# A change to a kernel

A Trainium2 kernel in raw Bass. Each change is traced through the code before it is run; then its result is given, and at the end why.

## The inputs

From the reference program:

~~~python
D_MODEL = 1024
BATCH = 1
SEQ = 512
DEPTH = 1
CHUNK = 64
D_MIX = D_MODEL
SSD_HEADS = 8
SSD_HEAD_DIM = 64
SSD_INNER = SSD_HEADS * SSD_HEAD_DIM
SSD_GROUPS = 2
SSD_STATE = 128
CONV_WIDTH = 4
SSD_CONV_DIM = SSD_INNER + 2 * SSD_GROUPS * SSD_STATE
ATT_HEADS = 8
ATT_HEAD_DIM = 64
ATT_INNER = ATT_HEADS * ATT_HEAD_DIM
Q_BLOCK = 128
N_EXPERT_GROUPS = 4
EXPERTS_PER_GROUP = 4
N_EXPERTS = N_EXPERT_GROUPS * EXPERTS_PER_GROUP
TOP_K = 2
D_FF_EXPERT = 512
DEEPNORM_ALPHA = (2.0 * DEPTH) ** 0.25
DEEPNORM_BETA = (8.0 * DEPTH) ** -0.25
LN_EPS = 1e-5
RMS_EPS = 1e-5
IN_SIZES = (SSD_INNER, SSD_CONV_DIM, SSD_HEADS, ATT_INNER, ATT_INNER, ATT_INNER, ATT_HEADS)
D_IN_PROJ = SSD_INNER + SSD_CONV_DIM + SSD_HEADS + 3 * ATT_INNER + ATT_HEADS
DEPTH_2 = 2
N_MIXERS = 2
N_ATTN_LAYERS = (DEPTH_2 + 1) // 2
N_RWKV_LAYERS = DEPTH_2 // 2
DA_HEADS = 8
DA_HEAD_DIM = D_MODEL // (2 * DA_HEADS)
DA_QBLOCK = 128
RW_HEAD = 64
RW_HEADS = D_MODEL // RW_HEAD
RW_GN_EPS = 64e-5
def setup_inputs(seed=0):
    out = dict(first_inputs(seed))
    for name, value in second_inputs(seed + 1).items():
        if name != "x":
            out[name + "_2"] = value
    return out
def setup_inputs(seed=0):
    import zlib
    import numpy as np
    out = dict(_drawn_inputs(seed))
    spreads = {}
    factors = {'conv_b': 3.993,
     'router_group_b': 5.462,
     'router_expert_b': 5.397,
     'attn_subln_g_2': 6.278,
     'rw_w1_2': 8.0,
     'rw_w2_2': 8.0,
     'rw_a0_2': 5.613,
     'rw_k_k_2': 8.0,
     'rw_k_a_2': 8.0,
     'rw_lnx_g_2': 22.646,
     'rw_lnx_b_2': 23.475,
     'moe_rg_b_2': 6.131,
     'moe_re_b_2': 6.286}
    for name, (base, spread) in spreads.items():
        noise = np.random.default_rng([zlib.crc32(name.encode()), seed]).standard_normal(out[name].shape)
        drawn = base * np.exp(spread * noise) if base else spread * noise
        out[name] = __import__('jax').numpy.asarray(drawn.astype(out[name].dtype))
    for name, factor in factors.items():
        out[name] = (out[name] * factor).astype(out[name].dtype)
    return out
~~~

## The kernel

This version passes the check below. Parts that the changes do not touch are left out, as marked.

~~~python
from contextlib import ExitStack
import numpy as np
import concourse.bass as bass
from concourse import mybir
F32 = mybir.dt.float32
I32 = mybir.dt.int32
U32 = mybir.dt.uint32
ALU = mybir.AluOpType
ACT = mybir.ActivationFunctionType
AX = mybir.AxisListType.X
P = 128
T = 512
D = 1024
NT = T // P
NK = D // P
CH = 512
SLOTS = 6
# ... lines 18 to 24 left out
HEADS = 8
HD = 64
# ... lines 27 to 35 left out
DA_HEADS = 8
RC = 64
NC_R = T // RC
# ... lines 39 to 43 left out
        self.sem = sem
        self.total = 0
    def take(self, n):
        base = self.total
        self.total += n
        return base
# ... lines 50 to 56 left out
def build(nc, a, out, stop=None):
    ctx = ExitStack()
    with ctx:
        def sb(name, cols, dt=F32):
            return ctx.enter_context(nc.sbuf_tensor(name, [P, cols], dt))
        def signal(name):
            return Signal(ctx.enter_context(nc.semaphore(name)))
        ring = sb("ring", SLOTS * NK * CH)
        x_tok = sb("x_tok", NT * D)[:, :].rearrange("p (j d) -> p j d", j=NT)
        xt_mem = sb("xt_mem", NK * T)
        xT = xt_mem[:, :].rearrange("p (k t) -> p k t", k=NK)
        arena = sb("arena", 16448)
# ... lines 69 to 71 left out
        ps = ctx.enter_context(nc.psum_tensor("ps", [P, 8, 512], F32))
# ... lines 73 to 77 left out
        ident, mask_qk, upto, before, ones, low_ts, low_st, upto_st = (const(n) for n in range(8))
# ... lines 79 to 91 left out
        def slot(n):
            return ring[:, n * NK * CH:(n + 1) * NK * CH]
# ... lines 94 to 103 left out
        mm = signal("matmuls_done")
        tr = signal("transposes_done")
        ev = signal("act_evacuated")
# ... lines 107 to 120 left out
        act_b = signal("act_b_done")
        dve_a = signal("dve_a_done")
        dve_b = signal("dve_b_done")
        dve_c = signal("dve_c_done")
# ... lines 125 to 133 left out
        def load_chunk(eng, n):
            eng.dma_start(slot(n % SLOTS), stream[n]).then_inc(arrived[n % SLOTS].sem, 16)
        def wait_chunk(eng, n):
            eng.wait_ge(arrived[n % SLOTS].sem, 16 * (n // SLOTS + 1))
        def expert_src(l, e, kind):
            return a[f"experts{l}"][bass.ds(e, 1), kind, :, :].rearrange("e p n -> p (e n)")
        def load_expert_chunk(eng, l, e, kind, n):
            eng.dma_start(slot(n % SLOTS), expert_src(l, e, kind)).then_inc(arrived[n % SLOTS].sem, 16)
        used = {}
        def stream_mixer(sp, first, last):
            for n in range(first, last):
                if n - SLOTS in used:
                    sp.wait_ge(*used[n - SLOTS])
                if stream[n] is not None:
                    load_chunk(sp, n)
                else:
                    l = max(i for i in range(3) if moe_at[i] <= n)
                    load_expert_chunk(sp, l, (n - moe_at[l]) // 3, (n - moe_at[l]) % 3, n)
        def transpose_stage(src, dst):
            t0 = tr.take(NK)
            with nc.Block() as block:
                @block.tensor
                def _(pe):
                    for k in range(NK):
                        for j in range(NT):
                            ins = pe.transpose(ps[:, k, j * P:(j + 1) * P], src(j, k), ident)
                        ins.then_inc(tr.sem, 1)
                @block.scalar
                def _(act):
                    for k in range(0, NK, 2):
                        act.wait_ge(tr.sem, t0 + k + 1)
                        act.activation(dst[:, k, :], ps[:, k, :], ACT.Copy)
                @block.vector
                def _(dve):
                    for k in range(1, NK, 2):
                        dve.wait_ge(tr.sem, t0 + k + 1)
                        dve.tensor_copy(dst[:, k, :], ps[:, k, :])
# ... lines 171 to 175 left out
        def tail_bases():
            return {"alpha": act_a.take(NT), "stat": stat.take(NT), "sq": sq.take(NT), "scales": scaled.take(NT), "normed": ln_done.take(NT),
                    "turned": tr.take(2 * NT), "taken": act_b.take(2 * NT), "rows": [r.take(32) for r in rows_in]}
        def gather_rows(pool, y1, y2, slots_i):
            for j in range(NT):
                for n, y in enumerate((y1, y2)):
# ... lines 182 to 184 left out
        def alpha_rows(act, alpha):
            act.preload_act_table(ACT.Sqrt)
            for j in range(NT):
                act.activation(x_tok[:, j, :], x_tok[:, j, :], ACT.Copy, scale=alpha).then_inc(act_a.sem, 1)
        def update_rows(dve, link, j, n0, y1, y2, w1, w2):
            xj, mv = x_tok[:, j, :], mean_var[:, j, :]
# ... lines 191 to 194 left out
            for c in range(2):
                ins = dve.bn_stats(sums[:, j % 2, 6 * c:6 * c + 6], x_tok[:, j, c * CH:(c + 1) * CH])
            link(ins)
            dve.bn_aggr(mv[:, 0:2], sums[:, j % 2, :]).then_inc(stat.sem, 1)
            dve.wait_ge(sq.sem, n0["sq"] + j + 1)
            link(dve.reciprocal(mv[:, 3:4], mv[:, 2:3]))
            dve.tensor_scalar(mv[:, 1:2], mv[:, 0:1], mv[:, 3:4], -1.0, ALU.mult, ALU.mult).then_inc(scaled.sem, 1)
        def norm_rows(act, j, n0):
            mv = mean_var[:, j, :]
            act.wait_ge(stat.sem, n0["stat"] + j + 1)
            act.activation(mv[:, 2:3], mv[:, 1:2], ACT.Sqrt, bias=eps_ln).then_inc(sq.sem, 1)
            act.wait_ge(scaled.sem, n0["scales"] + j + 1)
            act.activation(x_tok[:, j, :], x_tok[:, j, :], ACT.Identity, bias=mv[:, 1:2], scale=mv[:, 3:4]).then_inc(ln_done.sem, 1)
# ... lines 208 to 225 stand in the diff
            xj = x_tok[:, j, :]
            link(dve.tensor_tensor(xj, xj, g_row, ALU.mult))
            return dve.tensor_tensor(xj, xj, b_row, ALU.add)
        def load_norm_rows(pool, g_src, b_src):
            pool.dma_start(g_row, g_src.partition_broadcast(P)).then_inc(loaded.sem, 16)
            pool.dma_start(b_row, b_src.partition_broadcast(P)).then_inc(loaded.sem, 16)
        def load_norm_cols(pool, g_src, b_src):
            with nc.allow_non_contiguous_dma("one value per partition"):
                pool.dma_start(g_col, g_src.rearrange("(k p) -> p k", p=P)).then_inc(loaded.sem, 16)
                pool.dma_start(b_col, b_src.rearrange("(k p) -> p k", p=P)).then_inc(loaded.sem, 16)
        g_col, b_col = small[:, 8:16], small[:, 16:24]
        R_PAD = 96
        router_area = arena[:, 2 * NK * T:2 * NK * T + (3 * NK + 5) * R_PAD]
# ... lines 239 to 244 left out
        def load_router(pool, l):
            NR, wr, brow = router_at(l)
            def load(dst, src):
                pool.dma_start(dst, src).then_inc(router_in.sem, 16)
# ... lines 249 to 262 left out
        wsmall = view(arena, 4128, NK, 64)
        brow = rows[0:1, 0:T]
        param_rows = view(arena, 12320, P)
        param_cols = small[:, 32:92]
        sign, bgate = small[0:64, 92:93], small[0:64, 93:94]
        def start_stage():
            l0, z0 = x_loaded.take(16), consts.take(1)
            with nc.Block() as block:
                @block.sync
                def _(sp):
                    sp.dma_start(x_tok, a["x"][0].rearrange("(j p) d -> p j d", p=P)).then_inc(x_loaded.sem, 16)
                    stream_mixer(sp, 0, 1)
                    sp.wait_ge(x_loaded.sem, l0 + 16)
                @block.scalar
                def _(act):
                    def load(dst, src):
                        act.dma_start(dst, src).then_inc(mixer_params.sem, 16)
# ... lines 280 to 293 left out
                def _(pool):
# ... lines 295 to 303 left out
                    for m, v in ((ident, 0.0), (mask_qk, 0.0), (upto, 1.0), (before, 1.0), (ones, 1.0),
# ... lines 305 to 342 left out
        EARLY_HEADS = 3
# ... lines 344 to 362 left out
        def in_proj_stage():
# ... lines 364 to 370 left out
            c0, m0, e0, z0 = consts.take(3), mm.take(len(jobs)), ev.take(len(jobs)), dve_a.take(32)
# ... lines 372 to 375 left out
            first = mixer_at[0]
            tmp = kT[0:64, 0, :]
            zeros = view(v_tok.rearrange("p j d -> p (j d)"), 0, D)
            for name, c in chunk_of.items():
                used[first + c] = (mm.sem, m0 + at[name, 3] + 1)
            def evicted(*job):
                return ev.sem, e0 + at[job] + 1
            with nc.Block() as block:
                @block.sync
                def _(sp):
# ... lines 386 to 393 left out
                    sp.wait_ge(dve_b.sem, g0 + 1)
# ... lines 395 to 397 left out
                    for n in range(2):
                        sp.wait_ge(*used[first + 2 + n])
                        sp.dma_start(slot(2 + n), gate_rows[n, :].partition_broadcast(P)).then_inc(rows_spread.sem, 16)
# ... lines 401 to 415 left out
                def _(pe):
                    pe.wait_ge(mixer_params.sem, params)
                    pe.transpose(ps[:, 7, 0:P], param_rows, ident).then_inc(tr.sem, 1)
                    for n, (name, j) in enumerate(jobs):
                        if n == 7:
                            pe.wait_ge(consts.sem, c0 + 3)
                        if n >= 8:
                            pe.wait_ge(ev.sem, e0 + n - 7)
                        bank = ps[:, n % 8, :]
# ... lines 425 to 428 left out
                        elif name == "gate_turned":
                            pe.wait_ge(dve_b.sem, g0 + 1)
# ... lines 431 to 434 left out
                        elif name == "xs_turned":
                            pe.wait_ge(act_b.sem, b0 + 1)
# ... lines 437 to 442 left out
                        else:
                            c = chunk_of[name]
                            if j == 0:
                                wait_chunk(pe, first + c)
# ... lines 447 to 456 left out
                        ins.then_inc(mm.sem, 1)
                @block.scalar
                def _(act):
                    link = Chain(act, act_chain)
                    act.wait_ge(tr.sem, t0 + 1)
                    act.activation(param_cols, ps[:, 7, 0:60], ACT.Copy).then_inc(consts.sem, 1)
                    act.wait_ge(consts.sem, c0 + 3)
                    for n, (name, j) in enumerate(jobs):
                        act.wait_ge(mm.sem, m0 + n + 1)
                        bank = ps[:, n % 8, :]
                        if name == "gate":
                            act.activation(gate_u, bank[0:64, :], ACT.Identity, bias=bgate, scale=sign).then_inc(ev.sem, 1)
# ... lines 469 to 490 left out
                        else:
                            c = chunk_of[name]
                            dst = {"xs": xbc[:, j, 3:515], "bc": xbc[:, 4 + j, 3:515], "q": qT[:, j, :], "k": kT[:, j, :]}[name]
                            ins = act.activation(dst, bank, ACT.Identity, bias=bcol[:, 4 * (c - 1) + j:4 * (c - 1) + j + 1])
                        ins.then_inc(ev.sem, 1)
# ... lines 496 to 501 left out
                        if (name, j) == ("k", 0):
# ... lines 503 to 505 left out
                            ins.then_inc(act_b.sem, 1)
                @block.vector
                def _(dve):
# ... lines 509 to 516 left out
                    dve.tensor_scalar(gate_c[32:64, :], gate_c[32:64, :], -1.0 / SCALE, None, ALU.mult).then_inc(dve_b.sem, 1)
# ... lines 518 to 536 left out
                    dve.wait_ge(*used[first + 4])
# ... lines 538 to 549 left out
        def ssd_and_attention_stage():
            PAIRS = HEADS // 2
# ... lines 552 to 554 left out
            c0, e0, p0 = dve_b.take(HEADS - EARLY_HEADS), act_a.take(HEADS), ln_done.take(HEADS)
# ... lines 556 to 558 left out
            turned = [[view(xt_mem, (4 + 2 * b + c) * T, T) for c in range(2)] for b in range(2)]
# ... lines 560 to 563 left out
            m0, x0, g0 = pe_a.take(2 * jobs), dve_a.take(jobs), act_a.take(2 * jobs)
# ... lines 565 to 571 left out
            with nc.Block() as block:
# ... lines 573 to 591 left out
                def _(pe):
# ... lines 593 to 625 left out
                    def product(n):
                        p, j = n // NT, n % NT
                        pe.wait_ge(act_b.sem, b0 + 2 * n + 2)
                        if n == 0:
                            pe.wait_ge(sq.sem, r0 + GROUPS)
                        else:
                            pe.wait_ge(dve_c.sem, d0 + n)
                        for i in range(j + 1):
                            for c in range(2):
                                h = 2 * p + c
                                ins = pe.matmul(ps[c * HD:(c + 1) * HD, 7, 0:P], v_tok[:, i, h * HD:(h + 1) * HD],
                                                turned[n % 2][c][:, i * P:(i + 1) * P], start=(i == 0), stop=(i == j))
                        ins.then_inc(pe_b.sem, 1)
# ... lines 639 to 742 left out
        def attention_stage(n_comp, q, k, v, dv_head, put, lam, heads_out):
            jobs = HEADS * NT
            prob = [[view(xt_mem, (2 * b + c) * T, T) for c in range(2)] for b in range(2)] + [[view(rows, c * T, T) for c in range(2)]]
            turned = [view(xt_mem, (4 + b) * T, T) for b in range(2)]
            DEEP = 8
            st = view(small, 696, DEEP, 8)
            m0, x0, e0 = pe_a.take(jobs * n_comp), dve_a.take(jobs * n_comp), act_a.take(jobs * n_comp)
# ... lines 750 to 773 left out
            with nc.Block() as block:
# ... lines 775 to 784 left out
                def _(pe):
# ... lines 786 to 818 left out
                    def product(n):
                        h = n // NT
                        pe.wait_ge(act_b.sem, c0 + order["tile", n] + 1)
                        if n >= 2:
                            pe.wait_ge(*((ev.sem, u0 + n - 1) if normed else (dve_c.sem, d0 + n - 1)))
                        for i in range(n % NT + 1):
                            ins = pe.matmul(ps[:, 6 + n % 2, 0:dv_head], turned[n % 2][:, i * P:(i + 1) * P],
                                            v[:, i, h * dv_head:(h + 1) * dv_head],
                                            start=(i == 0), stop=(i == n % NT))
                        ins.then_inc(pe_b.sem, 1)
# ... lines 829 to 924 left out
        def project_and_experts(l, alpha, mT, g_src, b_src, g_src_2, b_src_2, last=False):
# ... lines 926 to 930 left out
            def take(*shape, dt=F32):
                v = view(arena, at[0], *shape)
                at[0] += int(np.prod(shape))
                return v.bitcast(dt) if dt != F32 else v
# ... lines 935 to 985 left out
            first = moe_at[l] - 2
            m0, l0, n0 = mm.take(2 * NT), loaded.take(64), {"stat": stat.take(NT), "sq": sq.take(NT)}
# ... lines 988 to 991 left out
            with nc.Block() as block:
# ... lines 993 to 1021 left out
                def _(pool):
# ... lines 1023 to 1037 left out
                    if sent:
                        pool.wait_ge(*at_step("slotted", 1))
                        for j in range(NT):
                            for n in range(2):
                                pool.indirect_dma_start(out=xbuf, out_offset=bass.IndirectOffsetOnAxis(ap=slots_i[:, n, j:j + 1], axis=0),
                                                        in_=x_tok[:, j, :], in_offset=None).then_inc(steps["inputs_sent"].sem, 16)
# ... lines 1044 to 1059 left out
                def _(pe):
                    NR_, wr, brow = router_at(l)
                    def turn(j, c):
                        pe.wait_ge(*at_step("rows_added", 2 * j + c + 1))
                        for k in range(4):
                            to = (4 * c + k) * P
# ... lines 1066 to 1081 left out
                    for j in range(NT):
                        for c in range(2):
                            if j == 0:
                                wait_chunk(pe, first + c)
# ... lines 1086 to 1089 left out
                            ins.then_inc(mm.sem, 1)
# ... lines 1091 to 1114 left out
                    def expert(i, q):
                        if q < 2:
                            first_chunk = c0 + 3 * q
                            mem = [slot(n % SLOTS) for n in range(first_chunk, first_chunk + 3)]
                            there = [(arrived[n % SLOTS].sem, i * 16 + 16 * (n // SLOTS + 1))
                                     for n in range(first_chunk, first_chunk + 3)]
                        else:
                            mem = third_at
# ... lines 1123 to 1159 left out
                def _(act):
                    for j in range(NT):
                        act.wait_ge(stat.sem, n0["stat"] + j + 1)
                        act.activation(mean_var[:, j, 2:3], mean_var[:, j, 1:2], ACT.Sqrt, bias=eps_ln).then_inc(sq.sem, 1)
                        for c in range(2):
                            act.wait_ge(*at_step("rows_turned", 2 * j + c + 1))
                            act.activation(xT[:, 4 * c:4 * c + 4, j * P:(j + 1) * P],
                                           ps[:, 2 * j + c, :].rearrange("p (k t) -> p k t", k=4), ACT.Copy).then_inc(steps["rows_taken"].sem, 1)
# ... lines 1168 to 1199 left out
                def _(dve):
                    link = Chain(dve, dve_chain)
                    NR_, wr, brow = router_at(l)
                    def add_rows(j):
                        for c in range(2):
                            dve.wait_ge(mm.sem, m0 + 2 * j + c + 1)
# ... lines 1206 to 1267 left out
                    dve.tensor_tensor(expo, gl, bc(gmax, G), ALU.subtract).then_inc(steps["maxima_taken"].sem, 1)
# ... lines 1269 to 1276 left out
                    dve.tensor_tensor(ratio, m2, m1, ALU.subtract).then_inc(steps["maxima_taken"].sem, 1)
# ... lines 1278 to 1317 left out
                    fours = value(dve, slice(E + 2, E + 3), high=MAXB // AHEAD)
# ... lines 1319 to 1352 left out
        def after_experts(n):
            first = mixer_at[n]
            return first, view(slot((first + 4) % SLOTS), 0, NT, D), view(slot((first + 5) % SLOTS), 0, NT, D)
        def last_norm_stage(alpha, w1, w2, slots_i):
            y1, y2 = view(arena, NK * T, NT, D), view(arena, 2 * NK * T, NT, D)
            n0, l0, d0, o0 = tail_bases(), loaded.total, dve_b.take(NT), stored.take(16 * NT)
            with nc.Block() as block:
                @block.sync
                def _(sp):
                    for j in range(NT):
                        sp.wait_ge(dve_b.sem, d0 + j + 1)
                        sp.dma_start(out[0, j * P:(j + 1) * P, :], x_tok[:, j, :]).then_inc(stored.sem, 16)
# ... lines 1365 to 1374 left out
                def _(dve):
                    link = Chain(dve, dve_chain)
                    def finish(j):
                        dve.wait_ge(ln_done.sem, n0["normed"] + j + 1)
                        gain_rows(dve, link, j).then_inc(dve_b.sem, 1)
                    dve.wait_ge(loaded.sem, l0)
                    for j in range(NT):
                        update_rows(dve, link, j, n0, y1, y2, w1, w2)
                        if j > 0:
                            finish(j - 1)
                    finish(NT - 1)
        q2 = view(arena, 0, DA_HEADS, T)
        k2 = view(arena, NK * T, DA_HEADS, T)
        v2 = view(arena, 2 * NK * T, NT, D)
        o2 = view(arena, 3 * NK * T, NT, D)
# ... lines 1390 to 1402 stand in the diff
            with nc.Block() as block:
                @block.sync
                def _(sp):
                    sp.wait_ge(rows_in[0].sem, n0["rows"][0] + 32)
                    load_chunk(sp, first + 3)
# ... lines 1408 to 1414 stand in the diff
                    pool.wait_ge(dve_b.sem, d0 + 1)
                    pool.dma_start(lam_rows, a["attn_lambda_2"][0].partition_broadcast(P)).then_inc(loaded.sem, 16)
                    with nc.allow_non_contiguous_dma("one value per partition"):
                        pool.dma_start(subln, a["attn_subln_g_2"][0].unsqueeze(1)).then_inc(loaded.sem, 16)
# ... lines 1419 to 1465 stand in the diff
                    dve.wait_ge(act_a.sem, a0 + 1)
                    link(dve.tensor_tensor(lam, sums_of[:, 0:1], sums_of[:, 1:2], ALU.subtract))
                    dve.tensor_scalar(lam, lam, LAMBDA_INIT, None, ALU.add)
                    link(dve.tensor_scalar(subln, subln, 1.0 - LAMBDA_INIT, None, ALU.mult))
        rT = view(arena, 0, NK, T)
        k3 = view(arena, NK * T, NK, T)
        v3 = view(arena, 2 * NK * T, NT, D)
        w2a2 = rows[:, 0:D]
        h_wa = rows[:, D:D + T]
        h_g = rows[:, D + T:D + 2 * T]
# ... lines 1476 to 1480 left out
        def norm_rkv_stage(alpha, w1, w2, slots_i):
            first, y1, y2 = after_experts(2)
            mixes = {"v": 2, "w": 3, "a": 4, "g": 5, "r": 0, "k": 1}
            order = list(mixes)
            xx = view(arena, 3 * NK * T, NK, T)
            buf = {"v": k3, "w": rT, "a": k3, "g": rT, "r": k3, "k": xx}
            lora = slot((first + 3) % SLOTS)
            lora_w, lora_a, lora_g = view(lora, 0, NK, DECAY_LORA), view(lora, 512, NK, AAA_LORA), view(lora, 1024, NK, GATE_LORA)
            param_rows = view(lora, 2304, P)
            mu = view(arena, 4 * NK * T, 6, NK)
# ... lines 1491 to 1495 left out
            t0, n0, l0, d0 = param_turned.take(1), tail_bases(), loaded.total, dve_b.take(1)
            m0, e0, p0, r0 = mm.take(28), ev.take(28), mixer_params.take(16 * 8), lora_in.take(16 * 3)
            x0, c0 = dve_a.take(NT + 5), consts.take(3)
            for c in range(6):
                used[first + c] = (mm.sem, m0 + (7, 8, 16, 20, 24, 28)[c])
            with nc.Block() as block:
                @block.sync
                def _(sp):
                    def load(dst, src):
                        sp.dma_start(dst, src).then_inc(mixer_params.sem, 16)
# ... lines 1506 to 1512 left out
                    for dst, src in ((lora_w, a["rw_w1_2"][0]), (lora_a, a["rw_a1_2"][0]), (lora_g, a["rw_g1_2"][0])):
                        sp.dma_start(dst, src.rearrange("(k p) n -> p k n", p=P)).then_inc(lora_in.sem, 16)
                    sp.wait_ge(stat.sem, n0["stat"] + NT)
                    for n in range(first + 4, first + SLOTS):
                        load_chunk(sp, n)
                    sp.wait_ge(dve_b.sem, d0 + 1)
                    load(w2a2[0:64, :], a["rw_w2_2"][0])
                    load(w2a2[64:128, :], a["rw_a2_2"][0])
                    sp.wait_ge(mm.sem, m0 + done["g2"])
                    load_chunk(sp, first + 3)
                    stream_mixer(sp, first + SLOTS, first + 8)
# ... lines 1524 to 1533 left out
                def _(dve):
                    link = Chain(dve, dve_chain)
                    def mix(n, of):
                        name = order[n]
                        for k in range(NK):
                            ins = dve.scalar_tensor_tensor(buf[name][:, k, of], xx[:, k, of], mu[:, mixes[name], k:k + 1],
                                                           xT[:, k, of], ALU.mult, ALU.add)
                        ins.then_inc(dve_a.sem, 1)
                    def mix_tile(j):
                        of = slice(j * P, (j + 1) * P)
                        if j == 0:
                            dve.wait_ge(consts.sem, c0 + 3)
                        dve.wait_ge(act_b.sem, n0["taken"] + 2 * j + 2)
                        if j == 0:
                            dve.tensor_tensor(xx[:, :, 1:P], xT[:, :, 0:P - 1], xT[:, :, 1:P], ALU.subtract)
                            link(dve.tensor_scalar(xx[:, :, 0:1], xT[:, :, 0:1], -1.0, None, ALU.mult))
# ... lines 1550 to 1561 left out
                    ins.then_inc(dve_b.sem, 1)
                    for n, free_after in ((2, "v"), (3, "w"), (4, "a")):
                        dve.wait_ge(mm.sem, m0 + done[free_after])
# ... lines 1565 to 1567 left out
                def _(pe):
# ... lines 1569 to 1571 left out
                    pe.transpose(ps[:, 7, 0:P], param_rows, ident).then_inc(param_turned.sem, 1)
                    for n, job in enumerate(jobs):
                        if n >= 8:
                            pe.wait_ge(ev.sem, e0 + n - 7)
                        bank = ps[:, n % 8, :]
                        name = job[0]
                        xm = buf[name]
                        if name == "v":
                            pe.wait_ge(dve_a.sem, x0 + job[2] + 1)
                        else:
                            pe.wait_ge(dve_a.sem, x0 + NT + order.index(name))
# ... lines 1583 to 1602 left out
                        ins.then_inc(mm.sem, 1)
# ... lines 1604 to 1608 left out
                def _(act):
# ... lines 1610 to 1619 left out
                    for n, job in enumerate(jobs):
                        act.wait_ge(mm.sem, m0 + n + 1)
                        bank = ps[:, n % 8, :]
                        if len(job) < 3:
                            dst, src, f = {"w": (h_wa[0:64, :], bank[0:64, :], ACT.Tanh), "a": (h_wa[64:128, :], bank[64:128, :], ACT.Copy),
                                           "g": (h_g, bank, ACT.Sigmoid), "g2": (h_g2, bank[0:GATE_LORA - P, :], ACT.Sigmoid)}[job]
                            act.wait_ge(dve_b.sem, d0 + 1)
                        else:
                            name, c, j = job
                            src, f = bank, ACT.Copy
                            dst = v3[:, j, c * CH:(c + 1) * CH] if name == "v" else (rT if name == "r" else k3)[:, 4 * c + j, :]
                        act.activation(dst, src, f).then_inc(ev.sem, 1)
# ... lines 1632 to 1646 left out
        def gate_half(pe, c, half):
# ... lines 1648 to 1650 left out
            else:
                pe.matmul(ps[:, c % 4, :], g2b[0:GATE_LORA - P, of], h_g2, start=False, stop=True).then_inc(mm.sem, 1)
# ... lines 1653 to 1661 left out
        def wkv_stage():
            first = mixer_at[2]
            mem = [slot((first + 2 + n) % SLOTS) for n in range(4)]
            logd, lr, cum, before_d, inv, decay, kk, norm = (view(mem[0], n * T, T) for n in range(8))
            H = RC
            UNITS = 8
            XX = view(mem[1], 0, UNITS, 2 * H)
# ... lines 1669 to 1673 left out
            S = view(mem[2], 20 * P, NC_R, HD)
# ... lines 1675 to 1692 left out
            PAIRS = ((0, 7), (4, 3), (2, 2), (6, 1))
# ... lines 1694 to 1700 left out
            E = {n: signal(f"wkv_{n}").sem for n in names}
            p_akm, d_low, d_akm, p_sq, a_sq, p_tt, d_tt = (signal(f"wkv_{n}").sem for n in (
                "products", "low_masked", "masked", "squared", "squares_taken", "t_products", "t_added"))
            p_s, d_s = signal("wkv_state_product").sem, signal("wkv_state").sem
            chain_v = signal("wkv_dve_chain").sem
# ... lines 1706 to 1724 left out
            with nc.Block() as block:
                @block.sync
                def _(sp):
                    def load(dst, src):
                        sp.dma_start(dst, src).then_inc(mixer_params.sem, 16)
# ... lines 1730 to 1738 left out
                def _(pool):
# ... lines 1740 to 1743 left out
                    def start_inverses(n):
                        for g, (u, _) in enumerate(PAIRS):
# ... lines 1746 to 1748 left out
                            pool.tensor_tensor(AKM[:, u:u + 2, 0, :], AKM[:, u:u + 2, 0, :], xt, ALU.subtract).then_inc(d_akm, 1)
# ... lines 1750 to 1794 left out
                def _(pe):
# ... lines 1796 to 1832 left out
                    def products(jj):
                        for j in (2 * jj, 2 * jj + 1):
                            for n, src in enumerate((B_T, K_T)):
                                for h in range(2):
                                    for e in range(2):
                                        at, to = slice(h * H, (h + 1) * H), (2 * (j % 2) + n) * P
# ... lines 1839 to 1977 left out
                def _(act):
# ... lines 1979 to 1996 left out
                    def take_squares(i, r):
                        for half in range(2):
# ... lines 1999 to 2001 left out
                            src, dst = ps[:, half, :].rearrange("p (u c) -> p u c", u=4), XX[:, 4 * half:4 * half + 4, :]
                            if r == ROUNDS - 1:
                                src, dst = src[:, :, 0:H], dst[:, :, 0:H]
# ... lines 2005 to 2042 left out
                def _(dve):
# ... lines 2044 to 2083 left out
                    def take_products(n, g):
                        u, bank = PAIRS[g]
# ... lines 2086 to 2198 left out
        def wkv_out_stage(mT, m0):
            LAST = NK - 1
            x0, v0, n0 = dve_a.take(3), act_a.take(2), padded.take(2)
            t0, e0, d0 = tr.take(NK), ev.take(NK), dve_b.take(NK)
# ... lines 2203 to 2340 left out
~~~

## The check

Each version is built for the chip and then run in the instruction-level simulator with its race detector on. The run must end, and the outputs must be finite and agree with the reference within bounds. A version can fail by a data race, a semaphore race, a deadlock, NaN or inf, wrong values, a read of memory that it has not written, or a refusal by the build. The simulator fills memory that was never written with NaN and refuses most reads of bytes that still belong to an earlier tile.

## Change 1, to the kernel above

~~~diff
--- before.py
+++ after.py
@@ -208,18 +208,18 @@
         def keep_busy(pe, count):
             for _ in range(count):
                 pe.matmul(ps[:, 7, :], ident, cst[:, 0:4 * P], start=True, stop=True)
-        def turn_rows(pe, j, n0):
+        def turn_rows(pe, j, n0, banks=None):
             pe.wait_ge(ln_done.sem, n0["normed"] + j + 1)
             for c in range(2):
                 for k in range(4):
                     at = (4 * c + k) * P
-                    ins = pe.transpose(ps[:, 2 * j + c, k * P:(k + 1) * P], x_tok[:, j, at:at + P], ident)
+                    ins = pe.transpose(ps[:, (2 * j if banks is None else banks) + c, k * P:(k + 1) * P], x_tok[:, j, at:at + P], ident)
                 ins.then_inc(tr.sem, 1)
-        def take_rows(act, j, n0):
+        def take_rows(act, j, n0, banks=None):
             for c in range(2):
                 act.wait_ge(tr.sem, n0["turned"] + 2 * j + c + 1)
                 for k in range(4 * c, 4 * c + 4):
-                    ins = act.activation(xT[:, k, j * P:(j + 1) * P], ps[:, 2 * j + c, (k % 4) * P:(k % 4 + 1) * P], ACT.Identity,
+                    ins = act.activation(xT[:, k, j * P:(j + 1) * P], ps[:, (2 * j if banks is None else banks) + c, (k % 4) * P:(k % 4 + 1) * P], ACT.Identity,
                                          scale=g_col[:, k:k + 1], bias=b_col[:, k:k + 1])
                 ins.then_inc(act_b.sem, 1)
         def gain_rows(dve, link, j):
@@ -1390,13 +1390,82 @@
         lam = cols[:, 8:9]
         lam_rows = rows[:, 0:256].rearrange("p (n d) -> p n d", n=4)
         subln = cols[:, 10:11]
+        HT = T // 2
+        def token_blocks(m):
+            return {"A11": m[:, 0:4, 0:HT], "A21": m[:, 0:4, HT:T], "A12": m[:, 4:8, 0:HT], "A22": m[:, 4:8, HT:T]}
+        def weight_blocks(w):
+            return {"B11": w[:, 0:4, 0:HT], "B12": w[:, 0:4, HT:T], "B21": w[:, 4:8, 0:HT], "B22": w[:, 4:8, HT:T]}
+        def with_token_sums(m, mem):
+            return {**token_blocks(m), **{f"S{n + 1}": mem[:, n * 4 * HT:(n + 1) * 4 * HT].rearrange("p (k t) -> p k t", k=4) for n in range(4)}}
+        def with_weight_sums(w, mem):
+            new = [mem[:, n * 4 * HT:(n + 1) * 4 * HT].rearrange("p (k t) -> p k t", k=4) for n in range(3)]
+            return {**weight_blocks(w), "T1": weight_blocks(w)["B12"], "T2": new[0], "T3": new[1], "T4": new[2]}
+        FACTORS = {1: ("A11", "B11"), 2: ("A12", "B21"), 3: ("S4", "B22"), 4: ("A22", "T4"), 5: ("S1", "T1"), 6: ("S2", "T2"), 7: ("S3", "T3")}
+        UNIT_ORDER = (1, 2, 6, 7, 5, 4, 3)
+        EMPTIED = {1: "P1", 2: "C11", 6: "U2", 7: "U3", 5: "U4", 4: "C21", 3: "C12"}
+        JOINS = ("C11", "U2", "U3", "C22", "U4", "C21", "C12")
+        def product_half(pe, p, x, w, bank, by_token, half):
+            xa, wb = x[FACTORS[p][0]], w[FACTORS[p][1]]
+            at = slice(half * P, (half + 1) * P)
+            for k in range(4):
+                lhs, rhs = (xa[:, k, at], wb[:, k, :]) if by_token else (wb[:, k, at], xa[:, k, :])
+                ins = pe.matmul(ps[:, bank, half * HT:(half + 1) * HT], lhs, rhs, start=(k == 0), stop=(k == 3))
+            return ins
+        def product(pe, p, x, w, bank, by_token):
+            product_half(pe, p, x, w, bank, by_token, 0)
+            return product_half(pe, p, x, w, bank, by_token, 1)
+        def bank_halves(bank):
+            return ps[:, bank, :].rearrange("p (n t) -> p n t", n=2)
+        def result_blocks(d, by_token):
+            lo, hi = d[:, 0:2, :], d[:, 2:4, :]
+            near, far = slice(0, HT), slice(HT, T)
+            if by_token:
+                return {"C11": lo[:, :, near], "C12": lo[:, :, far], "C21": hi[:, :, near], "C22": hi[:, :, far]}
+            return {"C11": lo[:, :, near], "C12": hi[:, :, near], "C21": lo[:, :, far], "C22": hi[:, :, far]}
+        def token_sum(dve, n, x):
+            return dve.tensor_tensor(*{1: (x["S1"], x["A21"], x["A22"], ALU.add), 2: (x["S2"], x["S1"], x["A11"], ALU.subtract),
+                                       3: (x["S3"], x["A11"], x["A21"], ALU.subtract), 4: (x["S4"], x["A12"], x["S2"], ALU.subtract)}[n])
+        def weight_sum(dve, n, w):
+            return dve.tensor_tensor(*{3: (w["T3"], w["B22"], w["B12"], ALU.subtract), 1: (w["T1"], w["B12"], w["B11"], ALU.subtract),
+                                       2: (w["T2"], w["B22"], w["T1"], ALU.subtract), 4: (w["T4"], w["T2"], w["B21"], ALU.subtract)}[n])
+        weights_summed = signal("weight_sums_ready")
+        tokens_summed = signal("token_sums_ready")
+        combined = signal("blocks_combined")
         def norm_qkv_stage(alpha, w1, w2, slots_i):
             first, y1, y2 = after_experts(1)
-            jobs = [(c, j) for j in range(NT) for c in range(2)] + [(c, j) for c in range(2, 6) for j in range(4)]
+            UNITS, V_UNITS = 6, 2
             n0, l0, lam0, d0 = tail_bases(), loaded.total, loaded.take(32), dve_b.take(1)
-            m0, e0 = mm.take(24), ev.take(24)
-            for c in range(6):
-                used[first + c] = (mm.sem, m0 + max(n for n, job in enumerate(jobs) if job[0] == c) + 1)
+            m0, e0 = mm.take(7 * UNITS), ev.take(UNITS)
+            ws0, ts0, cb0 = weights_summed.take(4 * UNITS), tokens_summed.take(4), combined.take(7 * UNITS)
+            V_STEPS = [(p, u) for p in (1, 2) for u in range(V_UNITS)] + [(p, u) for p in (4, 6, 7, 5, 3) for u in range(V_UNITS)]
+            V_JOINS = [("C11", 0), ("C11", 1), ("U2", 0), ("U2", 1)] + [(n, u) for u in range(V_UNITS) for n in ("U3", "C22", "U4", "C21")]
+            V_JOINS += [("C12", 0), ("C12", 1)]
+            made_order = V_STEPS + [(p, u) for u in range(V_UNITS, UNITS) for p in UNIT_ORDER]
+            join_order = V_JOINS + [(n, u) for u in range(V_UNITS, UNITS) for n in JOINS]
+            def made(p, u):
+                return mm.sem, m0 + made_order.index((p, u)) + 1
+            def joined(name, u):
+                return combined.sem, cb0 + join_order.index((name, u)) + 1
+            def copied(u):
+                return ev.sem, e0 + u + 1
+            def emptied(p, u):
+                return copied(u) if p == 1 else joined(EMPTIED[p], u)
+            def weights_ready(n, u):
+                return weights_summed.sem, ws0 + 4 * u + (3, 1, 2, 4).index(n) + 1
+            def tokens_ready(n):
+                return tokens_summed.sem, ts0 + n
+            x = with_token_sums(xT, arena[:, 3 * NK * T:4 * NK * T])
+            sums_mem = [arena[:, 2048:5120], arena[:, 5120:8192], arena[:, 5120:8192]] + [slot((first + n) % SLOTS)[:, 0:3072] for n in (0, 1, 0)]
+            w = [with_weight_sums(slot((first + u) % SLOTS).rearrange("p (k n) -> p k n", k=NK), sums_mem[u]) for u in range(UNITS)]
+            to = [result_blocks(v2[:, :, u * CH:(u + 1) * CH], True) if u < V_UNITS else
+                  result_blocks((q2, k2)[(u - 2) // 2][:, 4 * (u % 2):4 * (u % 2) + 4, :], False) for u in range(UNITS)]
+            v_banks = {1: 0, 2: 2, 4: 4, 6: 6, 7: 0, 5: 2, 3: 4}
+            bank_of = {(p, u): v_banks[p] + u for p, u in V_STEPS}
+            bank_of |= {job: (6 + n) % 8 for n, job in enumerate(made_order[len(V_STEPS):])}
+            def before_in_bank(job):
+                return [other for other in made_order[:made_order.index(job)] if bank_of[other] == bank_of[job]][-1]
+            for u, last_use in enumerate((5, 4, 2, 3, 4, 5)):
+                used[first + u] = made(3, last_use)
             prods = view(rows, 512, 2, HD)
             sums_of = cols[:, 16:18]
             x0, a0 = dve_a.take(1), act_a.take(1)
@@ -1408,7 +1477,8 @@
                     sp.wait_ge(stat.sem, n0["stat"] + NT)
                     for n in range(first + 4, first + SLOTS):
                         load_chunk(sp, n)
-                    stream_mixer(sp, first + SLOTS, first + 12)
+                    for n in (2, 3, 1, 4, 0, 5):
+                        stream_mixer(sp, first + SLOTS + n, first + SLOTS + n + 1)
                 @block.gpsimd
                 def _(pool):
                     gather_rows(pool, y1, y2, slots_i)
@@ -1419,47 +1489,113 @@
                 @block.tensor
                 def _(pe):
                     keep_busy(pe, 13)
-                    turn_rows(pe, 0, n0)
-                    for n, (c, j) in enumerate(jobs):
-                        if c < 2:
-                            pe.wait_ge(act_b.sem, n0["taken"] + 2 * j + 2)
-                        else:
-                            pe.wait_ge(ev.sem, e0 + n - 7)
-                        if j == 0:
-                            wait_chunk(pe, first + c)
-                        w = slot((first + c) % SLOTS).rearrange("p (k n) -> p k n", k=NK)
-                        for k in range(NK):
-                            if c < 2:
-                                lhs, rhs = xT[:, k, j * P:(j + 1) * P], w[:, k, :]
-                            else:
-                                lhs, rhs = w[:, k, j * P:(j + 1) * P], xT[:, k, :]
-                            ins = pe.matmul(ps[:, n % 8, :], lhs, rhs, start=(k == 0), stop=(k == NK - 1))
-                        ins.then_inc(mm.sem, 1)
-                        if n < NT - 1:
-                            turn_rows(pe, n + 1, n0)
+                    for u in range(V_UNITS):
+                        wait_chunk(pe, first + u)
+                    for j in range(NT):
+                        if j >= 1:
+                            pe.wait_ge(act_b.sem, n0["taken"] + 2 * j)
+                        turn_rows(pe, j, n0, 6)
+                        pe.wait_ge(act_b.sem, n0["taken"] + 2 * j + 2)
+                        for u in range(V_UNITS):
+                            if j >= 2:
+                                pe.wait_ge(*weights_ready(4, u))
+                            for p in ((1, 2), (4,))[j // 2]:
+                                ins = product_half(pe, p, x, w[u], bank_of[p, u], True, j % 2)
+                                if j % 2:
+                                    ins.then_inc(mm.sem, 1)
+                    for p, u in V_STEPS[3 * V_UNITS:]:
+                        if p != 5:
+                            pe.wait_ge(*tokens_ready({6: 2, 7: 3, 3: 4}[p]))
+                        if p != 6:
+                            pe.wait_ge(*emptied(*before_in_bank((p, u))))
+                        product(pe, p, x, w[u], bank_of[p, u], True).then_inc(mm.sem, 1)
+                    for u in range(V_UNITS, UNITS):
+                        wait_chunk(pe, first + u)
+                        for p in UNIT_ORDER:
+                            if p in (6, 4):
+                                pe.wait_ge(*weights_ready({6: 2, 4: 4}[p], u))
+                            pe.wait_ge(*emptied(*before_in_bank((p, u))))
+                            product(pe, p, x, w[u], bank_of[p, u], False).then_inc(mm.sem, 1)
                 @block.scalar
                 def _(act):
                     alpha_rows(act, alpha)
                     act.wait_ge(loaded.sem, l0)
                     for j in range(NT):
                         norm_rows(act, j, n0)
-                        take_rows(act, j, n0)
-                    for n, (c, j) in enumerate(jobs):
-                        act.wait_ge(mm.sem, m0 + n + 1)
-                        dst = v2[:, j, c * CH:(c + 1) * CH] if c < 2 else (q2, k2)[(c - 2) // 2][:, 4 * (c % 2) + j, :]
-                        act.activation(dst, ps[:, n % 8, :], ACT.Copy).then_inc(ev.sem, 1)
+                        take_rows(act, j, n0, 6)
+                    for u in range(UNITS):
+                        act.wait_ge(*made(1, u))
+                        act.activation(to[u]["C22"], bank_halves(bank_of[1, u]), ACT.Copy).then_inc(ev.sem, 1)
                     act.wait_ge(dve_a.sem, x0 + 1)
                     act.activation(sums_of, sums_of, ACT.Exp).then_inc(act_a.sem, 1)
                 @block.vector
                 def _(dve):
                     link = Chain(dve, dve_chain)
+                    def weight_sums(u):
+                        wait_chunk(dve, first + u)
+                        if u == 2:
+                            dve.wait_ge(*made(7, 1))
+                        if u == 3:
+                            dve.wait_ge(*made(3, 0))
+                        if u == 4:
+                            dve.wait_ge(*made(3, 1))
+                        if u == 5:
+                            dve.wait_ge(*made(3, 3))
+                        weight_sum(dve, 3, w[u]).then_inc(weights_summed.sem, 1)
+                        weight_sum(dve, 1, w[u]).then_inc(weights_summed.sem, 1)
+                        dve.wait_ge(*weights_ready(1, u))
+                        weight_sum(dve, 2, w[u]).then_inc(weights_summed.sem, 1)
+                        dve.wait_ge(*weights_ready(2, u))
+                        weight_sum(dve, 4, w[u]).then_inc(weights_summed.sem, 1)
+                    def join(name, u):
+                        c = to[u]
+                        p = {"C11": 2, "U2": 6, "U3": 7, "C22": 5, "U4": 5, "C21": 4, "C12": 3}[name]
+                        bank = bank_halves(bank_of[p, u])
+                        dve.wait_ge(*made(p, u))
+                        if name == "C11":
+                            dve.wait_ge(*copied(u))
+                            ins = dve.tensor_tensor(c["C11"], bank, c["C22"], ALU.add)
+                        if name == "U2":
+                            ins = dve.tensor_tensor(c["C12"], bank, c["C22"], ALU.add)
+                        if name == "U3":
+                            dve.wait_ge(*joined("U2", u))
+                            ins = dve.tensor_tensor(c["C21"], bank, c["C12"], ALU.add)
+                        if name == "C22":
+                            dve.wait_ge(*joined("U3", u))
+                            ins = dve.tensor_tensor(c["C22"], bank, c["C21"], ALU.add)
+                        if name == "U4":
+                            ins = dve.tensor_tensor(c["C12"], bank, c["C12"], ALU.add)
+                        if name == "C21":
+                            ins = dve.tensor_tensor(c["C21"], c["C21"], bank, ALU.subtract)
+                        if name == "C12":
+                            dve.wait_ge(*joined("U4", u))
+                            ins = dve.tensor_tensor(c["C12"], bank, c["C12"], ALU.add)
+                        ins.then_inc(combined.sem, 1)
+                    for u in range(V_UNITS):
+                        weight_sums(u)
                     for j in range(NT):
                         update_rows(dve, link, j, n0, y1, y2, w1, w2)
+                    dve.wait_ge(act_b.sem, n0["taken"] + 2 * NT)
+                    token_sum(dve, 1, x).then_inc(tokens_summed.sem, 1)
+                    dve.wait_ge(*tokens_ready(1))
+                    token_sum(dve, 2, x).then_inc(tokens_summed.sem, 1)
+                    token_sum(dve, 3, x).then_inc(tokens_summed.sem, 1)
+                    dve.wait_ge(*tokens_ready(2))
+                    token_sum(dve, 4, x).then_inc(tokens_summed.sem, 1)
+                    for n, (name, u) in enumerate(V_JOINS):
+                        if n == 4 + 4 * V_UNITS:
+                            weight_sums(2)
+                        join(name, u)
                     dve.wait_ge(loaded.sem, l0)
-                    for j in range(NT):
-                        dve.wait_ge(tr.sem, n0["turned"] + 2 * j + 2)
-                        ins = gain_rows(dve, link, j)
-                    ins.then_inc(dve_b.sem, 1)
+                    for u in range(V_UNITS, UNITS):
+                        if u + 1 < UNITS:
+                            weight_sums(u + 1)
+                        for name in JOINS:
+                            join(name, u)
+                            if u < 4 and name in ("U2", "U4"):
+                                ins = gain_rows(dve, link, 2 * u - 4 + (name == "U4"))
+                                if (u, name) == (3, "U4"):
+                                    ins.then_inc(dve_b.sem, 1)
                     dve.wait_ge(loaded.sem, lam0 + 32)
                     link(dve.tensor_tensor(prods, lam_rows[:, 0:4:2, :], lam_rows[:, 1:4:2, :], ALU.mult))
                     dve.tensor_reduce(sums_of, prods, AX, ALU.add).then_inc(dve_a.sem, 1)
~~~

### Trace

1. Hunks in order.
   - `turn_rows` and `take_rows` gain `banks`. `None` keeps `2 * j + c`; a value of 6 gives banks 6 and 7.
   - New helpers are block views of 4 x 256 columns, seven-product factors, result blocks, and `token_sum` and `weight_sum`. There are three new semaphores.
   - In `norm_qkv_stage`, `mm` takes 42, `ev` 6, `weights_summed` 24, `tokens_summed` 4 and `combined` 42. Token sums go to arena 12288:16384. Weight sums go to arena 2048:5120, 5120:8192 (twice), then slots first+0, first+1, first+0.
   - SP reloads in the order 2, 3, 1, 4, 0, 5. PE, ACT and DVE bodies are rewritten.

2. Is the algebra right? S1=A21+A22, S2=S1-A11, S3=A11-A21, S4=A12-S2; T1=B12-B11, T2=B22-T1, T3=B22-B12, T4=T2-B21. C11=P1+P2, U2=P1+P6, U3=U2+P7, C22=U3+P5, U4=U2+P5, C21=U3-P4, C12=U4+P3. This is Winograd's form and is exact. For token-major units, bank half n is token tile n, so `lo`/`hi` are token halves. For feature-major units, bank half n is a feature tile, so C12 is `hi[near]` and C21 is `lo[far]`. Both match.

3. Does the `mm` numbering match what PE issues? `V_STEPS` begins (1,0),(1,1),(2,0),(2,1). The PE loop at j=1 has u outside and `for p in ((1, 2), (4,))[j // 2]` inside, so increments come as (1,0),(2,0),(1,1),(2,1). Thus `made(1, 1)` = m0+2 is met by product 2 of unit 0, before product 1 of unit 1 has its second half. This is a real mislabel and needs following.

4. ACT for u=1 waits m0+2, then reads bank 1. But ACT reaches its unit loop only after `take_rows(act, 3, n0, 6)`, which waits for `tr` at turned+8. PE increments that from the j=3 transposes, queued behind all four products of j=1. The Trainium skill states in its TensorE page that matmuls start and complete in program order, so mm is already at least m0+4. DVE's first join, `made(2, 0)`, follows `dve.wait_ge(act_b.sem, n0["taken"] + 2 * NT)`, which implies the same. No other wait uses positions 2 or 3: `before_in_bank` needs only relative order within a bank. Product 4 is issued (4,0),(4,1), as numbered. The mislabel is harmless here.

5. PSUM in the early part. j=0 transposes fill banks 6 and 7 after `keep_busy` on the same engine. Each later j waits `taken + 2 * j` before rewriting them, so ACT has read the previous pair. Products 1, 2, 4 go to banks 0/1, 2/3, 4/5. Half 0 ends before half 1 begins with `start`. The skill's PSUM page says `first_mm` clears bits and not data, so the finished half stays. No open group shares a bank.

6. Reuse in the V part. (6,u) takes banks 6/7 after PE's own wait `taken + 8`. (7,u) waits `copied(u)`, since only ACT reads product 1's bank. (5,u) waits C11,u. (3,u) waits C21,u. C21,0 needs products 7, 5 and 4, all issued before 3, so there is no cycle there.

7. Later units use bank (6+n)%8. n=0..7 lands on 6,7,0,1,2,3,4,5, whose prior jobs are (6,0),(6,1),(7,0),(7,1),(5,0),(5,1),(3,0),(3,1). The waits are U2, U3, U4 and C12 of units 0 and 1. n=8 reuses bank 6 after (1,2) via `copied(2)`. The last, n=27, has bank 1 and its predecessor is n=19, a middle job of unit 4 (product 5), released by U4,4. Each bank is read last by the job in `EMPTIED`; product 5's bank is read by C22 and then U4, and U4 is the one named.

8. Could DVE and PE wait on each other? DVE runs the sums of 0 and 1, the four token sums, 12 joins, sums of 2 (`made(7, 1)`, already due), then C12 for both. At u=2 it waits `made(3, 0)`, at u=3 `made(3, 1)`, at u=4 `made(3, 3)`. The last needs unit 3 on PE, whose weights were summed at u=2 and whose banks need joins of units 1 and 2 and copies. None of that lies after the wait. Unit 5 at the end needs sums made at u=4.

9. Weight-sum memory. Unit 2 overwrites 5120:8192 after `made(7, 1)`; unit 1's T2, T3, T4 are read by products 6, 7, 4, all at or before (7,1) in PE order. Slot first+0 is overwritten for unit 3 after (3,0), again for unit 5 after (3,3); slot first+1 for unit 4 after (3,1). Reloads of slots 0 and 1 wait on (3,5) and (3,4). T1 replaces B12 after T3 has been issued; no product reads B12. T2 and T4 have explicit waits on T1 and T2.

10. Do results hit live sums? Unit 3 writes q2 2048:4096 after (1,3), past unit 0's products. Unit 4 writes k2 4096:6144 after (1,4), past unit 2's reads of 5120:8192. Token sums at 12288:16384 lie beyond v2's end, 12288.

11. Does PE see T3 and T1? Product 6 waits `weights_ready(2, u)`, count 3, which covers T3 and T1; product 4 waits count 4. V units wait for all four at j=2. Product 5 skips the token wait, but product 6's `tokens_ready(2)` covers S1.

12. Join reads after writes: C11 waits `copied`; U3 waits U2; C22 waits U3; U4 reads C12, covered by U3's wait; C12 waits U4. Each join has one PSUM input, which the skill's PSUM page allows VectorE.

13. The removed `tr` wait before `gain_rows`: DVE's `taken + 8` wait covers both the transposes and ACT's writes of x_tok. The indices 0, 1, 2, 3 come from u=2 and 3; `dve_b` rises on the last, so `lam_rows` still overwrites `rows` afterwards. The `loaded` wait at l0 stands before them.

14. Early writes: DVE now writes arena 2048:8192 at the start of the block, beside `gather_rows` and `update_rows`. The places of `w1`, `w2`, `slots_i` and the previous stage's buffers, and any DMA still reading them, are in lines left out. Leaving 0:2048 alone is consistent with small live data there, but nothing printed proves it.

15. Weighing: the only concrete discrepancy, the swapped numbering, closes through the j=3 transpose wait. The riskiest new access is the early weight-sum write in step 14, which no printed line closes or breaks. The riskiest one printed is ACT's read of bank 1, closed by `act.wait_ge(tr.sem, n0["turned"] + 2 * j + c + 1)`. The forecast is a pass, with the unseen arena neighbours as the remaining risk.

Verdict before the run: it passes the check (chance of passing: 77 in 100).

### Result

The version passed the check. It also gave the right result on a Trainium2 chip.

## Why change 1 passed

A near version failed with a data race:

~~~text
RaceCondition: Single-core race (core 0)
WRITE(arena) without proper synchronization with prior op READ(arena) which is PE instruction #4230, but this WRITE is only synchronized with PE instructions through #4221.
Prior Instruction I-3422 :  PE Matmult wait:S[act_evacuated]>=44 out=[dt.float32@ps_set+512:[[4096, 128], [1, 256]]] in=[dt.float32@arena_set+6144:[[16448, 128], [1, 256]], dt.float32@arena_set+14336:[[16448, 128], [1, 128]]] start_tensor_calc=True stop_tensor_calc=False tile_size=(128, 128) tile_position=(0, 0) 
[cut]
~~~

From that version to this one:

~~~diff
--- before.py
+++ after.py
@@ -1534,4 +1534,6 @@
                     def weight_sums(u):
                         wait_chunk(dve, first + u)
+                        if u == 2:
+                            dve.wait_ge(*made(7, 1))
                         if u == 3:
                             dve.wait_ge(*made(3, 0))
@@ -1582,5 +1584,5 @@
                     token_sum(dve, 4, x).then_inc(tokens_summed.sem, 1)
                     for n, (name, u) in enumerate(V_JOINS):
-                        if n == 4:
+                        if n == 4 + 4 * V_UNITS:
                             weight_sums(2)
                         join(name, u)
~~~

The tightest reuse is `arena[:, 5120:8192]`, named twice in `sums_mem`: unit 1's weight sums are replaced there by unit 2's. Unit 1's last read of them is product 7, whose T3 lies at 6144:7168.

The near version called `weight_sums(2)` at `n == 4`, after join U2 of unit 1, so DVE had waited only for `made(6, 1)`. The message's read fits product (7, 1): `arena_set+6144` is T3, `arena_set+14336` is S3, and it is the first matmul of the group. The gap from #4221 to #4230 matches too: (6, 1)'s last matmul, eight of (7, 0), then (7, 1). The write is not printed; it is likely unit 2's T3, the first sum made.

Here `dve.wait_ge(*made(7, 1))` orders it, and the later place, `n == 4 + 4 * V_UNITS`, i.e. 12, comes after join U3 of unit 1, which itself waits for `made(7, 1)`. By the code either edit alone supplies the order (each alone: not run). The deciding rule, from the message and the code: a write over another engine's operand needs a wait that covers its last read.

The trace in hindsight. Step 9 decided it: it names the (7, 1) wait and that products 4, 6 and 7 of unit 1 end there.

Step 7 is false in "n=19, a middle job of unit 4 (product 5), released by U4,4": 19 − 14 = 5 picks product 4 from `UNIT_ORDER`, so the job is (4, 4), released by C21 of unit 4; the bank still closes.

The mislabelled `mm` order in steps 3 and 4 is real, and harmless for the reason given. Step 14 rested on left-out lines, and its "consistent with small live data there" was a guess; the pass settles that doubt for the simulator, and the chip gave the right result.

To carry over. When scratch memory is shared by successive units and its refill is scheduled among other work, list the last product that reads each old operand and check that the waits passed before the refill reach that product, not merely an earlier one.
